# A change to a kernel

A Trainium2 kernel in raw Bass. Each change is traced through the code before it is run; then its result is given, and at the end why.

## The inputs

From the reference program:

~~~python
D_MODEL = 1024
BATCH = 1
SEQ = 2048
DEPTH = 2
DEC_BATCH = 8
DEC_SEQ = 1
PAST_LEN = 4096
PAGE_SIZE = 128
HEAD_DIM = 64
GROUP_W = D_MODEL // 4
CONV_W = GROUP_W
CONV_K = 3
RWKV_W = GROUP_W
RWKV_HEADS = RWKV_W // HEAD_DIM
LORA_W = 64
LORA_A = 64
RWKV_SHIFT_W = 3 * RWKV_W + LORA_W + LORA_A
MLA_HEADS = GROUP_W // HEAD_DIM
Q_RANK = 256
KV_RANK = 128
NOPE_DIM = 64
ROPE_DIM = 32
V_DIM = HEAD_DIM
MLA_W = MLA_HEADS * V_DIM
N_MEM = 256
MEM_HEADS = 4
MEM_W = MEM_HEADS * HEAD_DIM
D_MIX = CONV_W + RWKV_W + MLA_W + MEM_W
IN_SPLITS = (CONV_W, CONV_W, CONV_W, CONV_W, RWKV_SHIFT_W, RWKV_W, Q_RANK, KV_RANK, ROPE_DIM, MLA_W, MEM_W, MEM_W)
D_IN = 4 * CONV_W + RWKV_SHIFT_W + RWKV_W + Q_RANK + KV_RANK + ROPE_DIM + MLA_W + 2 * MEM_W
RWKV_SPLITS = (RWKV_W, RWKV_W, RWKV_W, LORA_W, LORA_A)
Q_BLOCK = 128
RMS_EPS = 1e-6
LNX_EPS = 64e-5
ROPE_BASE = 10000.0
DECAY_SCALE = 0.6065306597
MLA_SCALE = (NOPE_DIM + ROPE_DIM) ** -0.5
NEG_INF = -1e30
~~~

The reference program's inputs, by name, type and shape:

~~~text
x_prompt: float32 [1, 2048, 1024]
x_sample: float32 [8, 1, 1024]
cache_ckv: float32 [2, 320, 128, 128]
cache_krope: float32 [2, 320, 128, 32]
cache_mem_k: float32 [2, 8, 256, 4, 64]
cache_mem_v: float32 [2, 8, 256, 4, 64]
state_conv: float32 [2, 8, 2, 256]
state_rwkv_shift: float32 [2, 8, 896]
state_rwkv: float32 [2, 8, 4, 64, 64]
page_table: int32 [8, 32]
mem_prompt: float32 [1, 256, 1024]
pre_norm_g: float32 [2, 1024]
post_norm_g: float32 [2, 1024]
w_in: float32 [2, 1024, 3360]
w_out: float32 [2, 1024, 1024]
conv_w: float32 [2, 3, 256]
rwkv_mu: float32 [2, 896]
rwkv_w0: float32 [2, 256]
rwkv_w2: float32 [2, 64, 256]
rwkv_a0: float32 [2, 256]
rwkv_a2: float32 [2, 64, 256]
rwkv_k_k: float32 [2, 256]
rwkv_k_a: float32 [2, 256]
rwkv_r_k: float32 [2, 4, 64]
rwkv_lnx_g: float32 [2, 256]
rwkv_lnx_b: float32 [2, 256]
mla_q_norm_g: float32 [2, 256]
mla_w_uq: float32 [2, 256, 384]
mla_kv_norm_g: float32 [2, 128]
mla_w_uk: float32 [2, 128, 4, 64]
mla_w_uv: float32 [2, 128, 4, 64]
mem_norm_g: float32 [2, 1024]
w_mem_k: float32 [2, 1024, 256]
w_mem_v: float32 [2, 1024, 256]
~~~

## The kernel

This version passes the check below. Parts that the changes do not touch are left out, as marked.

~~~python
from contextlib import ExitStack
import concourse.bass as bass
import numpy as np
from concourse import mybir
F32 = mybir.dt.float32
BF16 = mybir.dt.bfloat16
I32 = mybir.dt.int32
ALU = mybir.AluOpType
ACT = mybir.ActivationFunctionType
AX = mybir.AxisListType.X
MULT, ADD, SUB, POW, MAX, MIN = ALU.mult, ALU.add, ALU.subtract, ALU.pow, ALU.max, ALU.min
P = 128
D = 1024
KD = D // P
L = 2
S = 2048
NS = 8
T = 256
NB = S // T
IT = NB + 1
# ... lines 21 to 27 left out
KC = 512
# ... lines 29 to 33 left out
STEPS = sum((b // 2 + 1) * 8 for b in range(NB))
# ... lines 35 to 60 left out
FMZ = 15 * 128
FMW = FMZ + KC
# ... lines 63 to 96 left out
class Block:
    def __init__(self, l, block, m=None, e=None):
        self.m, self.e = m, e
        self.l, self.block, self.prompt = l, block, block is not None
        self.px = l * (IT + 1) + block + 1 if self.prompt else l * (IT + 1)
        if self.prompt:
            self.it, self.ip, self.tok, self.n, self.tiles = l * IT + block, l * NB + block, block * T, T, 2
        else:
            self.it, self.n, self.tiles = l * IT + NB, NS, 1
class Sig:
    def __init__(self, ctx, nc, name, n, base=0):
        self.h, self.n, self.base = ctx.enter_context(nc.semaphore(name)), n, base
    def at(self, it, k):
        return it * self.n + (k + self.base)
def build_program(nc, a):
    ctx = ExitStack()
    with ctx:
        def sb(name, shape, dt=F32):
            return ctx.enter_context(nc.sbuf_tensor(name, shape, dt))
        begun = []
        def sig(name, n, base=0):
            s = Sig(ctx, nc, name, n, base)
# ... lines 119 to 121 left out
        cst = sb("cst", [P, NCONST])
# ... lines 123 to 164 left out
        Sm = sb("Sm", [P, 2, KC]); PT = sb("PT", [P, 2, 4, P]); OO = sb("OO", [P, 8, P]);
# ... lines 166 to 172 left out
        PP = [ctx.enter_context(nc.psum_tensor(f"bank{i}", [P, 512], F32)) for i in range(8)]
# ... lines 174 to 216 left out
        def K(name, n=None, m=P):
            w = dict(CONSTS)[name] if n is None else n
# ... lines 219 to 226 left out
        s_const = sig("const_loaded", 0)
# ... lines 228 to 360 left out
        s_qb = sig("memory_queries_spread", 2)
        s_dml = [sig(f"decode_memory_loaded{i}", 16 * 8) for i in range(2)]
        s_dmx = sig("memory_partition_max", 1)
        s_dmr = sig("memory_max", 1)
        s_dms = sig("memory_scores_shifted", 1)
        s_dme = sig("memory_exponentials", 1)
        s_dmo = sig("memory_values_done", 1)
        s_dmk = sig("first_memory_keys_used", 1)
        s_dm = sig("decode_memory_done", 1, base=1)
# ... lines 370 to 377 stand in the diff
        def steps_done(B):
            return steps_before(B.l, B.m, B.e) + (B.m + 1) * 8
        @blk.sync
        def _(sp):
            for s in begun:
                sp.sem_inc(s.h, 1)
# ... lines 384 to 402 stand in the diff
                rows("mu", a["rwkv_mu"][sl, :])
                rows("w0", a["rwkv_w0"][sl, :])
                rows("a0", a["rwkv_a0"][sl, :])
                rows("kk", a["rwkv_k_k"][sl, :])
                rows("ka", a["rwkv_k_a"][sl, :])
                rows("rk", a["rwkv_r_k"][sl].rearrange("a h d -> a (h d)"))
                rows("lg", a["rwkv_lnx_g"][sl, :])
                rows("lb", a["rwkv_lnx_b"][sl, :])
                rows("qn", a["mla_q_norm_g"][sl, :])
# ... lines 412 to 426 stand in the diff
                load_x(l * (IT + 1), S)
                put(postg[:, :], a["post_norm_g"][sl, :].broadcast_to([P, D]))
                put(wuq[:, :, :], a["mla_w_uq"][sl].rearrange("a (t p) n -> p (a t) n", p=P))
                put(wukn[:, :], a["mla_w_uk"][sl].rearrange("a r h d -> (a r) (h d)"))
# ... lines 431 to 482 stand in the diff
                        sp.dma_start(dmv[q][:, b, :, :], a["cache_mem_v"][sl, 4 * q + b].rearrange("a (t p) h d -> p (a t) (h d)", p=P)).then_inc(s_dml[q].h, 16)
            sp.wait_ge(s_od.h, L * IT * s_od.n + 1)
            sp.wait_ge(s_state.h, L * s_state.n + 1)
            sp.wait_ge(s_co.h, L * IT * s_co.n + 1)
            sp.wait_ge(s_mem["out"].h, L * s_mem["out"].n + 1)
        @blk.tensor
        def _(pe):
            def mm(out, lhsT, rhs, start=True, stop=True):
                return pe.matmul(out, lhsT, rhs, start=start, stop=stop, skip_group_check=True)
            def tr(out, in_, w):
# ... lines 493 to 499 stand in the diff
                        last = tr(PP[dt // 2][:, c:c + w], xn[0:w, dt * P:(dt + 1) * P], w)
                    last.then_inc(sig_out.h, k)
# ... lines 502 to 508 stand in the diff
                last.then_inc(s_xt.h, k)
            def halves(bank, n, parts=P):
                return PP[bank][0:parts, :].rearrange("p (a t) -> p a t", a=2)[:, :, 0:n]
            def project(B):
                it, n, w = B.it, B.n, min(B.n, P)
                for t, (g, i, c, f) in enumerate(TILES):
                    if B.prompt and i == 0:
                        pe.wait_ge(s_wi[g % 2].h, s_wi[g % 2].at(B.ip, loads_of_slot(g)))
# ... lines 517 to 520 left out
                        else:
                            pe.wait_ge(s_pv.h, s_pv.at(it, DVE_TILES.index(q) + 1))
                    if B.prompt:
                        for k in range(KD):
                            last = mm(PP[t % 4][0:f, 0:T + NS], win[:, g % 2, k, c:c + f], hT[:, k, :], k == 0, k == KD - 1)
                        last.then_inc(s_pj.h, 1)
                    if (t + 1 == NTILES) or TILES[t + 1][0] != g:
                        side = SIDE.get(GROUPS[g][0])
# ... lines 529 to 535 stand in the diff
                    for p in range(2):
                        last = mm(halves(bank, B.n)[:, p, :], w2a2[r0:r0 + 64, p * P:(p + 1) * P],
                                  pr[r0:r0 + 64, 6, 1:1 + B.n])
                last.then_inc(s_lo.h, 1)
            def key_norms(B):
                pe.wait_ge(s_sq.h, s_sq.at(B.it, 1))
                mm(halves(6, B.n), bones, T2[:, :, 0:B.n]).then_inc(s_sqd.h, 1)
            def latent_norms(B):
# ... lines 544 to 559 left out
            def latent_queries(B):
# ... lines 561 to 564 left out
                    cols = slice((h % 2) * T, (h % 2) * T + n)
                    if B.prompt:
                        last = mm(PP[4 + h // 2][0:NOPE, cols], wukn[:, h * NOPE:(h + 1) * NOPE], ckr[:, 0:n])
                    else:
                        last = mm(PP[4 + h // 2][:, cols], wukT[:, h, :], Q96[0:NOPE, h, 0:n])
                last.then_inc(s_ql.h, 1)
                for i in range(2):
                    last = mm(halves(6 + i, n, RD), K("rot", m=RD), qr[:, 2 * i:2 * i + 2, 0:n])
# ... lines 573 to 579 stand in the diff
                    last = tr(PP[5][0:w, j * P:j * P + P], ckr[:, j * P:j * P + w], P)
# ... lines 581 to 587 stand in the diff
                    last = tr(PP[6][0:w, j * RD:(j + 1) * RD], krr[:, j * P:j * P + w], RD)
                last.then_inc(s_kn.h, 1)
            SIDE = dict(ckv=lora, qd=key_norms, mq=latent_norms, cc=bonus, cb=queries, cg=latent_queries,
                        rg=latents, ag=rotary_rows)
            def rwkv_chunks(B):
                ip = B.ip
                pe.wait_ge(s_rt.h, s_rt.at(B.it, 1))
                pe.wait_ge(s_kvd.h, s_kvd.at(B.it, 1))
# ... lines 596 to 689 left out
            def attention(B, l, m, e):
                n0 = steps_before(l, m, e)
                def scores(kc, s):
                    h, j = s % NH, s % 8 // NH
                    if s >= 2:
                        pe.wait_ge(s_am.h, n0 + (kc * 8 + (s - 1)))
                    mm(PP[s % 2][:, :], Q96[:, h, j * P:(j + 1) * P],
                       keysT[:, h, bass.ds((kc + s // 8) * KC, KC)]).then_inc(s_as.h, 1)
                def turn(kc, s):
                    pe.wait_ge(s_ae.h, n0 + (kc * 8 + (s + 1)))
                    if s >= 2:
                        pe.wait_ge(s_ar.h, n0 + (kc * 8 + (s - 1)))
# ... lines 702 to 704 left out
                def values(kc, s):
                    pe.wait_ge(s_ar.h, n0 + (kc * 8 + (s + 1)))
                    pe.wait_ge(s_ao.h, n0 + (kc * 8 + max(s - 1, 0) + s_ao.base))
                    for i in range(4):
                        last = mm(PP[4 + s % 2][:, 0:R], PT[:, s % 2, i, :], ckvN[:, bass.ds(kc * 4 + i, 1), :],
                                  i == 0, i == 3)
                    last.then_inc(s_av.h, 1)
                def step(kc, ahead):
                    for s in range(8):
                        if s + 1 < 8 or ahead:
                            turn(kc, s + 1)
                        if s + 3 < 8 or ahead:
                            scores(kc, s + 3)
                        values(kc, s)
                scores(0, 0)
# ... lines 720 to 728 stand in the diff
                    group_norm(B, 0)
                    pe.wait_ge(s_hT.h, s_hT.at(B.px + 1, 2))
                    pe.wait_ge(s_on.h, s_on.at(B.ip, 1))
                    for j in range(2):
                        for h in range(NH):
                            last = tr(PP[6 + j][:, h * P:(h + 1) * P], OO[:, j * NH + h, :], P)
                    last.then_inc(s_ot.h, 1)
                    group_norm(B, 1)
# ... lines 737 to 809 left out
            def sample_rwkv(l):
                pe.wait_ge(s_pv.h, s_pv.at(l * IT + NB, len(DVE_TILES)))
# ... lines 812 to 815 left out
                    last.then_inc(s_sb.h, 1)
                for i in range(7):
                    tr(PP[4 + i // 4][0:NS, (i % 4) * P:(i % 4 + 1) * P], raw[:, i, :], P)
                for p in range(2):
                    last = tr(PP[7][0:NS, p * P:(p + 1) * P], u[:, p, 2:2 + NS], P)
                last.then_inc(s_sr.h, 1)
            def sample_attention(l):
                pe.wait_ge(s_dp.h, s_dp.at(l, 1))
# ... lines 824 to 830 stand in the diff
                    for i in range(4):
                        tr(PP[g % 2][:, i * P:(i + 1) * P], kvg[slot][:, 4 * g + i, :], P)
                    tr(PP[2 + g % 2][:, 0:P], krg[slot][:, g * P:(g + 1) * P], P).then_inc(s_dt.h, 1)
                def score(n, b, slot, g):
                    pe.wait_ge(s_dtr.h, n * 8 + (g + 1 + s_dtr.base))
                    o = PP[5 - slot]
                    mm(o[:, 16 * g:16 * g + 16], T2f[:, (g % 2) * P:(g % 2) * P + P], QR4[:, bass.ds(b, 1), :], True, False)
                    for i in range(4):
# ... lines 839 to 859 left out
                def step(i, k):
                    nxt = (i, 1) if k == 0 else (i + 1, 0)
                    turn(*nxt, 0, 4)
                    values(l * NS + i * 2 + k, k)
                    turn(*nxt, 4, 5)
                    turn_values(l * NS + i * 2 + k)
                    turn(*nxt, 5, 8)
                def spread_queries(p):
                    pe.wait_ge(s_qe.h, s_qe.at(l, p + 1))
                    for q in range(2):
                        last = mm(PP[6 + q][:, :], ones, xn[:, q * 512:(q + 1) * 512])
                    last.then_inc(s_qb.h, 1)
                turn(0, 0, 0, 2)
                spread_queries(0)
# ... lines 874 to 880 stand in the diff
                values(l * NS + NS - 1, 1)
                turn_values(l * NS + NS - 1)
            def sample_memory(l):
                pe.wait_ge(s_dme.h, s_dme.at(l, 1))
                mm(PP[7][:, 0:64], ones, Pb[:, 0:64])
                for b in range(NS):
                    for p in range(2):
                        for t in range(2):
                            c, w = (b * 2 + p) * 2, ((b // 4 * 2 + t) * 4 + b % 4) * 4 + 2 * p
# ... lines 890 to 897 stand in the diff
                pe.wait_ge(s_mw.h, s_mw.at(l, s_mw.n))
                pe.wait_ge(s_mem["hT"].h, s_mem["hT"].at(l, 1))
                wm = kv[:, 0:4096].rearrange("p (k n) -> p k n", k=KD)
                for j in range(2):
                    for k in range(KD):
                        last = mm(PP[4 + j][:, :], hT[:, k, j * P:(j + 1) * P], wm[:, k, :], k == 0, k == KD - 1)
                    last.then_inc(s_mem["kv"].h, 1)
                    if j == 0:
                        turn_x(l * (IT + 1), 0, 2)
                pe.wait_ge(s_mem["kvr"].h, s_mem["kvr"].at(l, 1))
                for p in range(2):
# ... lines 909 to 915 stand in the diff
                    tr(PP[0][:, i * NS:(i + 1) * NS], shn[:, i * P:(i + 1) * P], NS)
                for p in range(2):
                    tr(PP[0][:, 64 + 16 * p:80 + 16 * p], cvn[:, p * P:(p + 1) * P], 16)
# ... lines 919 to 925 stand in the diff
                turn_x(l * (IT + 1) + 1, 1)
                def block(B, m, e):
                    pe.wait_ge(s_hT.h, s_hT.at(B.px, 2))
                    project(B)
                    rwkv_chunks(B)
                    attention(B, l, m, e)
                    attention_out(B)
                    memory(B)
                    project_out(B)
# ... lines 935 to 941 stand in the diff
                group_norm(B, 0)
                group_norm(B, 1)
                sample_attention(l)
                attention_out(B)
                sample_memory(l)
                project_out(B)
        @blk.vector
        def _(v):
# ... lines 950 to 990 left out
            def rwkv_prepare(B):
# ... lines 992 to 1025 left out
                v.tensor_tensor(t1, t1, t2, MULT)
                drain()
                for p in range(2):
                    v.tensor_scalar(T2[:, p, 0:n], aa[:, p, 0:n], -1.0, V("ka", p), ADD, MULT)
                drain()
                v.scalar_tensor_tensor(kx, t2, 1.0, kx, ADD, MULT)
                drain()
                v.tensor_tensor(t2, rx, kx, MULT)
                drain()
# ... lines 1035 to 1041 stand in the diff
                    v.tensor_tensor(b_, b_, eN[:, :, :], MULT)
                    v.tensor_tensor(Kt[:, :, :], kx, eN[:, :, :], MULT)
                    tt = lambda t: t.rearrange("p a (j t) -> p a j t", j=2)
                    v.tensor_tensor(KR[:, :, :, 0, :], tt(T1[:, :, :]), tt(eK[:, :, :]), MULT)
                    last = v.tensor_tensor(KR[:, :, :, 1, :], tt(rx), tt(eP[:, :, :]), MULT)
                else:
                    drain()
                    last = v.tensor_copy(Ls[:, :, 0:n], t1)
                last.then_inc(s_rt.h, 1)
# ... lines 1051 to 1211 left out
                drain()
                v.tensor_tensor(y, y, bon[:, :, 0:n], ADD)
                drain()
                v.scalar_tensor_tensor(mix[:, 2:4, 0:n], mix[:, 2:4, 0:n], 0.5, y, MULT, MULT).then_inc(s_lvr.h, 1)
            def attention_begin(B):
                v.memset(ml[:, 0, :], -NEG)
                v.memset(ml[:, 1, :], 0.0)
                drain()
            def attention(B, l, m, e):
# ... lines 1221 to 1228 stand in the diff
                    drain()
                    v.tensor_reduce(ml[:, 2, u:u + 1], Sm[:, s % 2, :], AX, MAX)
                    drain()
                    v.scalar_tensor_tensor(ml[:, 3, u:u + 1], ml[:, 2, u:u + 1], -MLA_SCALE, ml[:, 0, u:u + 1], MULT, MIN).then_inc(s_an.h, 1)
                def sums(kc, s):
                    u = s % 8
                    v.wait_ge(s_ae.h, n0 + (kc * 8 + (s + 1)))
                    v.scalar_tensor_tensor(ml[:, 1, u:u + 1], ml[:, 1, u:u + 1], ml[:, 4, u:u + 1], ml[:, 5, u:u + 1], MULT, ADD)
                    v.tensor_copy(ml[:, 0, u:u + 1], ml[:, 3, u:u + 1])
                def accumulate(kc, s):
                    v.wait_ge(s_av.h, n0 + (kc * 8 + (s + 1) + s_av.base))
                    v.scalar_tensor_tensor(OO[:, s, :], OO[:, s, :], ml[:, 4, s:s + 1], PP[4 + s % 2][:, 0:R], MULT, ADD)\
                        .then_inc(s_ao.h, 1)
                def step(kc, ahead):
                    for s in range(8):
                        if s + 3 < 8 or ahead:
                            masked_max(kc, s + 3)
                        if s + 2 < 8 or ahead:
                            sums(kc, s + 2)
                        accumulate(kc, s)
                masked_max(0, 0)
                masked_max(0, 1)
                v.memset(OO[:, :, :], 0.0)
                sums(0, 0)
# ... lines 1253 to 1261 stand in the diff
                drain()
                v.tensor_tensor(OO[:, :, :], OO[:, :, :], scalars(ml[:, 2, :], P), MULT).then_inc(s_on.h, 1)
            def gate_attention(B):
                n = B.n
                v.wait_ge(s_uv.h, s_uv.at(B.it, 1))
                for p in range(2):
                    last = v.scalar_tensor_tensor(mix[:, 4 + p, 0:n], mix[:, 4 + p, 0:n], 0.5, PP[4 + p][:, 0:n], MULT, MULT)
                if B.prompt:
                    last.then_inc(s_uvr.h, 1)
# ... lines 1271 to 1313 left out
            def sample_rwkv(l):
# ... lines 1315 to 1319 left out
                for i in range(5):
# ... lines 1321 to 1323 left out
                    for q in range(2):
                        rows = PP[2 * (i % 2) + q][:, :].rearrange("p (a j) -> p a j", j=64)
                        s_ = S0[:, 8 * q:8 * q + 8, :]
                        w_ = SW[:, 8 * q:8 * q + 8, :]
                        if i == 0:
                            v.tensor_tensor(SD[:, 8 * q:8 * q + 8, :], s_, rows, MULT)
                        elif i == 1:
                            v.tensor_tensor(w_, s_, rows, MULT)
# ... lines 1332 to 1334 left out
                        elif i == 2:
                            v.tensor_tensor(w_, rows, scalars(sab[:, 8 * q:8 * q + 8], 64), MULT)
                            drain()
                            v.tensor_tensor(SD[:, 8 * q:8 * q + 8, :], SD[:, 8 * q:8 * q + 8, :], w_, SUB)
                        elif i == 3:
                            for b in range(4):
                                vb = pr[:, 4:6, 1 + 4 * q + b:2 + 4 * q + b].broadcast_to([P, 2, 64])
                                v.tensor_tensor(w_[:, 2 * b:2 * b + 2, :], rows[:, 2 * b:2 * b + 2, :], vb, MULT)
                            drain()
                            v.tensor_tensor(SD[:, 8 * q:8 * q + 8, :], SD[:, 8 * q:8 * q + 8, :], w_, ADD)
                        else:
                            v.tensor_tensor(w_, SD[:, 8 * q:8 * q + 8, :], rows, MULT)
# ... lines 1347 to 1364 left out
            def sample_attention(l):
# ... lines 1366 to 1387 left out
                def softmax_of(i, slot):
# ... lines 1389 to 1403 left out
                    v.tensor_tensor(st[:, 20:24], PP[6][:, 64:68], Pb[:, P:P + 4], ADD)
                    v.tensor_copy(dav, PP[6][0:NH, P:2 * P]).then_inc(s_dvc.h, 1)
                    drain()
                    v.reciprocal(st[:, 20:24], st[:, 20:24])
                    cn = ckr[:, bass.ds(b, 1)].broadcast_to([P, NH])
                    v.tensor_tensor(st[:, 24:28], Pb[:, P:P + 4], cn, MULT)
                    drain()
                    v.wait_ge(s_dvt.h, k + 1)
                    v.tensor_tensor(st[:, 24:28], st[:, 24:28], PP[6][:, 0:4], ADD)
# ... lines 1413 to 1419 stand in the diff
                v.tensor_copy(st[:, 47:48], st[:, 46:47]).then_inc(s_otr.h, 1)
                memory_scores(l, 1)
            def sample_memory(l):
                s4 = msc.rearrange("p (q t x) -> p q t x", q=2, t=2)
                x3 = lambda t: t.rearrange("p (q x) -> p q x", q=2)
                v.tensor_tensor(x3(mmx), s4[:, :, 0, :], s4[:, :, 1, :], MAX).then_inc(s_dmx.h, 1)
                v.wait_ge(s_dmr.h, s_dmr.at(l, 1))
                for t in range(2):
# ... lines 1428 to 1442 left out
                    v.tensor_tensor(t4, o4[H, :, :, h], rr, MULT)
                    drain()
                    mx = mix[H, 6:8, 0:NS].rearrange("p a b -> p b a")
                    v.scalar_tensor_tensor(mx, mx, 0.5, t4, MULT, MULT)
                drain()
                v.tensor_copy(st[:, 45:46], st[:, 46:47]).then_inc(s_dm.h, 1)
                v.tensor_copy(st[:, 47:48], st[:, 46:47]).then_inc(s_mix.h, 1)
            v.memset(st[:, 40:48], 0.0)
            v.memset(kv[:, 4096:10240], 0.0)
            v.memset(X0[:, :, :], 0.0)
# ... lines 1453 to 1459 stand in the diff
                v.memset(u[:, :, 0:2], 0.0)
                v.memset(BD[:, :, :], 0.0)
                drain()
                normalise_rows(s_mem["ss"], s_mem["xn"], s_mem["tp"], s_mem["pw"], s_mem["pr"], l, 2, P, 1)
                take_h(s_mem["tp"], s_mem["hT"], l, "mn", T)
                v.wait_ge(s_mem["kv"].h, s_mem["kv"].at(l, 2))
                for j in range(2):
                    v.tensor_copy(T1[:, j, :], PP[4 + j][:, 0:256])
                    last = v.tensor_copy(memV[:, j, :], PP[4 + j][:, 256:512])
# ... lines 1469 to 1520 left out
                gate_attention(B)
                drain()
                sample_memory(l)
                residual(B)
        @blk.scalar
        def _(act):
            act.wait_ge(s_mw.h, 32)
            act.dma_start(xres[0, S:S + NS, :], a["x_sample"][:, 0, :]).then_inc(s_xcopy.h, 16)
# ... lines 1529 to 1536 stand in the diff
                        act.activation(junk[0:w, j * D:(j + 1) * D], memx[0:w, j, :], ACT.Square, accum_out=st[0:w, j:j + 1]).then_inc(sums.h, k)
# ... lines 1538 to 1544 stand in the diff
                        act.dma_start(a["mem_v"][sl, j * P:(j + 1) * P, :].rearrange("a m c -> (a m) c"), memV[:, j, :]).then_inc(s_mem["out"].h, 16)
                def sum_squares(px, tiles=2, out=xn):
                    act.wait_ge(s_x.h, s_x.at(px, 16))
                    for j in range(tiles):
                        if j:
                            act.drain()
                        act.activation(out[:, 0:D], xin[:, j, :], ACT.Square, accum_out=st[:, j:j + 1]).then_inc(s_ss.h, 2 // tiles)
                    act.drain()
# ... lines 1553 to 1565 left out
                def begin(B):
# ... lines 1567 to 1651 left out
                    act.wait_ge(s_coe.h, s_coe.at(it, 1))
                    for out, src in ((a["ckv"], cko), (a["krope"], kro)):
                        if B.prompt:
                            o = out[sl, bass.ds(B.tok, T), :].rearrange("a (t p) c -> p (a t) c", p=P)
                            act.dma_start(o, src[:, :, :]).then_inc(s_co.h, 16)
                        else:
                            act.dma_start(out[sl, S:S + NS, :].rearrange("a p c -> p (a c)"), src[0:NS, 0, :]).then_inc(s_co.h, 16)
                    for i in range(4, 8):
# ... lines 1660 to 1666 stand in the diff
                        act.dma_start(wout[:, i % 2, :], src).then_inc(s_wo[i % 2].h, 16)
                def decode_output_weights(it, i0, i1):
                    for i in range(i0, i1):
                        k = OUT_ORDER[i]
                        act.dma_start(woutd[i], a["w_out"][sl, k * P:(k + 1) * P, :].rearrange("a p n -> (a p) n")).then_inc(s_wo[i % 2].h, 16)
                def finish(B):
                    it, w = B.it, min(B.n, P)
                    if B.prompt:
# ... lines 1675 to 1690 left out
                def block(B, m, e):
# ... lines 1692 to 1713 left out
                    def probs(kc, s):
                        u = s % 8
                        act.wait_ge(s_an.h, n0 + (kc * 8 + (s + 1)))
                        act.activation(Sm[:, s % 2, :], Sm[:, s % 2, :], ACT.Exp, bias=ml[:, 3, u:u + 1],
                                       scale=MLA_SCALE, accum_out=ml[:, 5, u:u + 1])
                        act.activation(ml[:, 4, u:u + 1], ml[:, 0, u:u + 1], ACT.Exp, bias=ml[:, 3, u:u + 1], scale=-1.0).then_inc(s_ae.h, 1)
                    def take(kc, s):
                        act.wait_ge(s_at.h, n0 + (kc * 8 + (s + 1) + s_at.base))
                        act.wait_ge(s_av.h, n0 + (kc * 8 + max(s - 1, 0) + s_av.base))
                        act.activation(PT[:, s % 2, :, :], PP[2 + s % 2][:, :].rearrange("p (a t) -> p a t", a=4), ACT.Copy).then_inc(s_ar.h, 1)
                    def step(kc, ahead):
                        for s in range(8):
                            if s + 1 < 8 or ahead:
# ... lines 1727 to 1735 stand in the diff
                        last = act.activation(OT[:, :, j * P:(j + 1) * P], PP[6 + j][:, :].rearrange("p (h t) -> p h t", h=NH), ACT.Copy)
                    last.then_inc(s_otr.h, 1)
                    for j in range(2):
                        act.wait_ge(s_mx.h, s_mx.at(ip, j + 1))
                        for q in range(4):
                            last = act.activation(Pm[j][:, q, :], PP[4 * j + q // 2][:, (q % 2) * T:(q % 2) * T + T], ACT.Exp,
                                                  bias=mst[j][1][:, q:q + 1], scale=MEM_SCALE, accum_out=mst[j][2][:, q:q + 1])
                        last.then_inc(s_me.h, 1)
# ... lines 1744 to 1747 left out
                        last.then_inc(s_mtr.h, 1)
                    variance_root(B)
                    finish(B)
                act.wait_ge(s_vr.h, s_vr.at(l, 1))
                act.mul(nvec[:, 0:2], V("w0", 0, 2), 0.5)
                act.mul(nvec[:, 2:4], V("a0", 0, 2), 0.5)
                act.drain()
                px = l * (IT + 1)
# ... lines 1756 to 1762 stand in the diff
                act.wait_ge(s_xt.h, s_xt.at(px, 2))
                normalise(px + 1, 0)
                act.wait_ge(s_mem["kv"].h, s_mem["kv"].at(l, 2))
                take_h(px, 0, slice(T, T + NS), 2)
                memory_out()
                take_h(px + 1, 0, tile_cols(0))
                normalise(px + 1, 1)
                take_h(px + 1, 1, tile_cols(1))
# ... lines 1771 to 1792 left out
                        act.activation(PT[:, g % 2, :, :], PP[g % 2][:, :].rearrange("p (a t) -> p a t", a=4), ACT.Copy)
                        act.activation(T2f[:, (g % 2) * P:(g % 2) * P + P], PP[2 + g % 2][:, 0:P], ACT.Copy).then_inc(s_dtr.h, 1)
                def exponentials(i, k):
                    act.wait_ge(s_dx.h, l * NS + i * 2 + (k + 1))
                    act.activation(Pb[:, 0:P + 4], T1f[:, 0:P + 4], ACT.Exp, scale=MLA_SCALE).then_inc(s_dxe.h, 1)
                def step(i, k):
                    nxt = (i, 1) if k == 0 else (i + 1, 0)
                    copies(*nxt, 0, 3)
# ... lines 1801 to 1812 stand in the diff
                act.wait_ge(s_dms.h, s_dms.at(l, 1))
                act.activation(Pb[:, 0:64], msc, ACT.Exp, scale=MEM_SCALE).then_inc(s_dme.h, 1)
                finish(B)
        @blk.gpsimd
        def _(pool):
            pool.memset(zero[:, :], 0)
            pool.memset(zerof[:, :], 0.0)
            pool.memset(mhalf[:, :], -0.5)
            pool.drain()
            pool.wait_ge(s_const.h, 32)
            with nc.allow_non_contiguous_dma(reason="page numbers"):
                for s in range(4):
                    pool.dma_start(pgi[s * NPG:(s + 1) * NPG, :], a["page_table"].rearrange("b n -> n b")).then_inc(s_pg.h, 16)
            pool.wait_ge(s_pg.h, 16 * 4)
            pool.tensor_copy(pgf[:, :], pgi[:, :])
            pool.drain()
# ... lines 1829 to 1835 stand in the diff
                    half = half.unsqueeze(2)
                pool.tensor_tensor(ap, ap, half.broadcast_to(list(ap.shape)), POW).then_inc(done.h, k)
# ... lines 1838 to 1844 stand in the diff
                    pool.tensor_scalar(st[:, 4 + j:5 + j], st[:, 4 + j:5 + j], 1.0 / D, EPS, MULT, ADD)
                    pool.drain()
                    pool.tensor_tensor(st[:, 4 + j:5 + j], st[:, 4 + j:5 + j], mhalf[:, :], POW).then_inc(s_xr.h, k)
            def out_roots(B):
# ... lines 1849 to 1855 stand in the diff
                x_roots(l * (IT + 1) + 1)
                def block(B, m, e):
                    x_roots(B.px + 1)
                    out_roots(B)
                prompt_loop(lambda: pool, block, l)
                B = Block(l, None)
                pool.tensor_copy(idx[:, :], pgf[:, :])
                pool.drain()
                pool.tensor_scalar(pgf[:, :], pgf[:, :], float(NPHYS * 4), None, ADD)
                pool.drain()
                def gather(b):
                    if b == 0:
                        pool.wait_ge(s_rt.h, s_rt.at(l * IT + NB, 1))
                    elif b == 1:
                        pool.wait_ge(s_pj.h, s_pj.at(l * NB + NB - 1, NTILES))
# ... lines 1871 to 1892 left out
_OUTS = [("xres", (L + 1, S + T, D)), ("ckv", (L, S + NS, R)), ("krope", (L, S + NS, RD)),
         ("mem_k", (L, NM, 256)), ("mem_v", (L, NM, 256)), ("conv_p", (L, 2, 256)), ("conv_s", (L, NS, 2, 256)),
         ("shift_p", (L, 896)), ("shift_s", (L, NS, 896)), ("st_p", (L, NH, HD, HD)), ("st_s", (L, NS, NH, HD, HD))]
def kernel(**inputs):
# ... lines 1897 to 1904 left out
    arrays["fm"] = np.where(c <= q + FMZ, 0.0, NEG).astype(ml_dtypes.bfloat16)
# ... lines 1906 to 1912 left out
    return (g["xres"][L, :S][None], g["xres"][L, S:S + NS][:, None],
            g["ckv"][:, :S][:, None], g["ckv"][:, S:][:, :, None],
            g["krope"][:, :S][:, None], g["krope"][:, S:][:, :, None],
            g["mem_k"].reshape(L, 1, NM, NH, HD), g["mem_v"].reshape(L, 1, NM, NH, HD),
            g["conv_p"][:, None], g["conv_s"], g["shift_p"][:, None], g["shift_s"],
            g["st_p"][:, None], g["st_s"])
~~~

## The check

Each version is built for the chip and then run in the instruction-level simulator with its race detector on. The run must end, and the outputs must be finite and agree with the reference within bounds. A version can fail by a data race, a semaphore race, a deadlock, NaN or inf, wrong values, a read of memory that it has not written, or a refusal by the build. The simulator fills memory that was never written with NaN and refuses most reads of bytes that still belong to an earlier tile.

## Change 1, to the kernel above

~~~diff
--- before.py
+++ after.py
@@ -370,8 +370,8 @@
         xres, csd = a["xres"], a["cs"]
         blk = ctx.enter_context(nc.Block())
         def prompt_loop(eng, body, l):
-            with eng().Fori(0, NB // 2) as m:
-                with eng().Fori(0, 2) as e:
+            for m in range(NB // 2):
+                for e in range(2):
                     body(Block(l, m * 2 + e, m, e), m, e)
         def steps_before(l, m, e):
             return l * STEPS + (m + e) * (m + 1) * 8
@@ -384,19 +384,17 @@
             sp.dma_start(cst[:, :], a["cst"]).then_inc(s_const.h, 16)
             sp.dma_start(fmask[:, :], a["fm"]).then_inc(s_const.h, 16)
             sp.wait_ge(s_const.h, 32)
-            with sp.Fori(0, L) as l:
+            for l in range(L):
                 sl = bass.ds(l, 1)
                 count = [0]
                 def put(dst, src):
                     sp.dma_start(dst, src).then_inc(s_lw.h, 16)
                     count[0] += 16
-                sp.wait_ge(s_const.h, 32)
                 sp.wait_ge(s_dv.h, s_dv.at(l, 0))
                 sp.dma_start(memx, a["mem_prompt"][0].rearrange("(t p) d -> p t d", p=P)).then_inc(s_mtl.h, 16)
                 def rows(name, src):
                     n = dict(VECS)[name]
                     sp.dma_start(vecrow[VOFF[name]:VOFF[name] + n, :], src.rearrange("a (n p) -> (a n) p", p=P)).then_inc(s_lvl.h, 16)
-                sp.wait_ge(s_const.h, 32)
                 sp.wait_ge(s_vr.h, s_vr.at(l, 0))
                 rows("pre", a["pre_norm_g"][sl, :])
                 rows("conv", a["conv_w"][sl].rearrange("a k c -> a (k c)"))
@@ -412,15 +410,12 @@
                 rows("kn", a["mla_kv_norm_g"][sl, :])
                 rows("mn", a["mem_norm_g"][sl, :])
                 wm = kv[:, 0:4096].rearrange("p (k n) -> p k n", k=KD)
-                sp.wait_ge(s_const.h, 32)
                 sp.wait_ge(s_dm.h, s_dm.at(l, 0))
                 sp.dma_start(wm[:, :, 0:256], a["w_mem_k"][sl].rearrange("a (k p) n -> p (a k) n", p=P)).then_inc(s_mw.h, 16)
                 sp.dma_start(wm[:, :, 256:512], a["w_mem_v"][sl].rearrange("a (k p) n -> p (a k) n", p=P)).then_inc(s_mw.h, 16)
-                sp.wait_ge(s_const.h, 32)
                 sp.wait_ge(s_od.h, s_od.at(l * IT, 0))
                 def load_x(px, tok):
                     sp.wait_ge(s_xn.h, s_xn.at(px, 0))
-                    sp.wait_ge(s_const.h, 32)
                     src = xres[sl, bass.ds(tok, T), :].rearrange("a (t p) d -> p (a t) d", p=P)
                     sp.dma_start(xin[:, :, :], src).then_inc(s_x.h, 16)
                 sp.wait_ge(s_xcopy.h, 32 + 16 * L)
@@ -431,52 +426,44 @@
                 put(wuv[:, :], a["mla_w_uv"][sl].rearrange("a r h d -> (a r) (h d)"))
                 put(w2a2[0:64, :], a["rwkv_w2"][sl].rearrange("a r c -> (a r) c"))
                 put(w2a2[64:128, :], a["rwkv_a2"][sl].rearrange("a r c -> (a r) c"))
-                sp.wait_ge(s_const.h, 32)
                 sp.wait_ge(s_state.h, s_state.at(l, 0))
                 put(shn[:, :], a["state_rwkv_shift"][sl].rearrange("a b c -> (a b) c"))
                 put(cvn[:, :], a["state_conv"][sl].rearrange("a b k c -> (a b k) c"))
                 assert count[0] == s_lw.n
-                with sp.If(l == 0):
+                if l == 0:
                     sp.wait_ge(s_xcopy.h, 32 + 16 * L)
                     sp.dma_start(xres[0, T:S, :], a["x_prompt"][0, T:S, :]).then_inc(s_xrest.h, 16)
                 sp.wait_ge(s_xrest.h, 16)
                 def block(B):
                     it, tok, n = B.it, (B.tok if B.prompt else S), B.n
-                    sp.wait_ge(s_const.h, 32)
                     sp.wait_ge(s_kvd.h, s_kvd.at(it, 0))
                     dst = cs[:, :, 0:n]
                     sp.dma_start(dst, csd[:, :, bass.ds(tok, n)].rearrange("c p t -> p c t")).then_inc(s_cs.h, 16)
                     if not B.prompt:
-                        sp.wait_ge(s_const.h, 32)
                         sp.wait_ge(s_od.h, s_od.at(it, 0))
                         sp.dma_start(xin[0:n, 0, :], xres[sl, tok:tok + n, :].rearrange("a p d -> p (a d)")).then_inc(s_xl.h, 16)
                         return
                     for g, (_, c0, w) in enumerate(GROUPS):
                         if g == 6:
-                            sp.wait_ge(s_const.h, 32)
                             sp.wait_ge(s_od.h, s_od.at(it, 0))
                             load_x(B.px + 1, tok + T)
-                        sp.wait_ge(s_const.h, 32)
                         sp.wait_ge(s_pj.h, s_pj.at(B.ip, 0 if g < 2 else LAST[g - 2] + 1))
                         src = a["w_in"][sl, :, c0:c0 + w].rearrange("a (k p) n -> p (a k) n", p=P)
                         for k0, k1 in ([(0, KD)] if c0 else [(1, KD), (0, 1)]):
                             sp.dma_start(win[:, g % 2, k0:k1, 0:w], src[:, k0:k1, :]).then_inc(s_wi[g % 2].h, 16)
                 def prompt_block(B, m, e):
                     block(B)
-                    sp.wait_ge(s_const.h, 32)
                     sp.wait_ge(s_xn.h, s_xn.at(B.px + 1, 2))
                     src = xres[sl, bass.ds(B.tok, T), :].rearrange("a (t p) d -> p (a t) d", p=P)
                     sp.dma_start(xin[:, :, :], src).then_inc(s_xl.h, 16)
                 prompt_loop(lambda: sp, prompt_block, l)
                 block(Block(l, None))
-                sp.wait_ge(s_const.h, 32)
                 sp.wait_ge(s_rt.h, s_rt.at(l * IT + NB, 1))
                 for b in range(NS):
                     sp.dma_start(S0[:, 2 * b:2 * b + 2, :],
                                  a["state_rwkv"][sl, b].rearrange("a (p h) i j -> (h i) (a p) j", p=2)).then_inc(s_sl.h, 16)
                 for q in range(2):
                     if q:
-                        sp.wait_ge(s_const.h, 32)
                         sp.wait_ge(s_dv.h, s_dv.at(l, NS - 1))
                     for b in range(4):
                         sp.dma_start(dmk[q][:, b, :, :], a["cache_mem_k"][sl, 4 * q + b].rearrange("a (t p) h d -> p (a t) (h d)", p=P)).then_inc(s_dml[q].h, 16)
@@ -493,7 +480,6 @@
                 return pe.transpose(out, in_, ident[0:w, 0:w])
             def transpose_rows(sig_in, sig_out, it, tiles, w, k):
                 for j in range(tiles):
-                    pe.wait_ge(s_const.h, 32)
                     pe.wait_ge(sig_in.h, sig_in.at(it, j + 1))
                     for dt in range(KD):
                         c = (dt % 2) * T + j * P
@@ -502,7 +488,6 @@
             def turn_x(px, j, k=1):
                 if j:
                     pe.wait_ge(s_hT.h, s_hT.at(px, j))
-                pe.wait_ge(s_const.h, 32)
                 pe.wait_ge(s_xn.h, s_xn.at(px, j + k))
                 for dt in range(KD):
                     last = tr(PP[6 + dt // 4][:, (dt % 4) * P:(dt % 4 + 1) * P], xn[:, dt * P:(dt + 1) * P], P)
@@ -529,7 +514,6 @@
                         if side:
                             side(B)
             def lora(B):
-                pe.wait_ge(s_const.h, 32)
                 pe.wait_ge(s_of.h, s_of.at(B.it, 0))
                 pe.wait_ge(s_th.h, s_th.at(B.it, 1))
                 for r0, bank in ((0, 4), (64, 5)):
@@ -573,7 +557,6 @@
                 last.then_inc(s_ql.h, 1)
             def latents(B):
                 w = min(B.n, P)
-                pe.wait_ge(s_const.h, 32)
                 pe.wait_ge(s_qla.h, s_qla.at(B.it, 1))
                 mm(PP[4][0:RD, 0:B.n], K("rot", m=RD), krr[:, 0:B.n]).then_inc(s_kr.h, 1)
                 for j in range(B.tiles):
@@ -581,7 +564,6 @@
                 last.then_inc(s_kr.h, 1)
             def rotary_rows(B):
                 w = min(B.n, P)
-                pe.wait_ge(s_const.h, 32)
                 pe.wait_ge(s_qlr.h, s_qlr.at(B.it, 1))
                 pe.wait_ge(s_krr.h, s_krr.at(B.it, 1))
                 for j in range(B.tiles):
@@ -720,9 +702,8 @@
                 scores(0, 1)
                 turn(0, 0)
                 scores(0, 2)
-                with pe.If(m > 0):
-                    with pe.Fori(0, m) as kc:
-                        step(kc, True)
+                for kc in range(m):
+                    step(kc, True)
                 step(m, False)
             def attention_out(B):
                 if B.prompt:
@@ -824,7 +805,6 @@
                 mm(PP[4][:, 0:32], K("rep", m=RD), qr2[:, :, 0:NS])
                 mm(PP[4][:, 64:96], ones, T1f[:, 0:32], True, False)
                 mm(PP[4][:, 64:96], ones[0:RD, :], T3f[0:RD, 0:32], False, True).then_inc(s_dq.h, 1)
-                pe.wait_ge(s_const.h, 32)
                 pe.wait_ge(s_dqr.h, s_dqr.at(l, 1))
                 def keys(n, slot, g):
                     pe.wait_ge(s_dtr.h, n * 8 + (max(g - 1, 0) + s_dtr.base))
@@ -874,7 +854,7 @@
                 turn(0, 0, 2, 5)
                 spread_queries(1)
                 turn(0, 0, 5, 8)
-                with pe.Fori(0, NS // 2 - 1) as i:
+                for i in range(NS // 2 - 1):
                     step(i, 0)
                     step(i, 1)
                 step(NS // 2 - 1, 0)
@@ -890,8 +870,7 @@
                             last = mm(PP[6][:, c:c + 2], dmv[b // 4][:, b % 4, t, p * P:(p + 1) * P], Pb[:, w:w + 2], t == 0, t == 1)
                 last.then_inc(s_dmo.h, 1)
             pe.wait_ge(s_const.h, 32)
-            with pe.Fori(0, L) as l:
-                pe.wait_ge(s_const.h, 32)
+            for l in range(L):
                 pe.wait_ge(s_lvl.h, s_lvl.at(l, s_lvl.n))
                 mm(PP[7][:, 0:NVEC], vecrow[:, :], ident[0:NVEC, 0:NVEC]).then_inc(s_vt.h, 1)
                 transpose_rows(s_mem["xn"], s_mem["tp"], l, 2, P, 1)
@@ -909,7 +888,6 @@
                     for j in range(2):
                         last = tr(PP[1][:, p * T + j * P:p * T + (j + 1) * P], T1[:, j, p * P:(p + 1) * P], P)
                 last.then_inc(s_mem["kt"].h, 1)
-                pe.wait_ge(s_const.h, 32)
                 pe.wait_ge(s_lw.h, s_lw.at(l, s_lw.n))
                 mm(PP[0][:, 0:NS], shn[:, 0:P], ident[0:NS, 0:NS])
                 for i in range(1, 7):
@@ -919,7 +897,6 @@
                 for h in range(NH):
                     last = tr(PP[2][0:64, h * P:(h + 1) * P], wukn[:, h * 64:(h + 1) * 64], P)
                 last.then_inc(s_wt.h, 1)
-                pe.wait_ge(s_const.h, 32)
                 pe.wait_ge(s_hT.h, s_hT.at(l * (IT + 1), 2))
                 turn_x(l * (IT + 1) + 1, 0)
                 pe.wait_ge(s_wr.h, s_wr.at(l, 1))
@@ -935,7 +912,6 @@
                 prompt_loop(lambda: pe, block, l)
                 B = Block(l, None)
                 prompt_states(l)
-                pe.wait_ge(s_const.h, 32)
                 pe.wait_ge(s_fpr.h, s_fpr.at(l, 1))
                 project(B)
                 sample_rwkv(l)
@@ -1035,7 +1011,6 @@
                 v.tensor_tensor(t2, t2, scalars(V("rk", 0, 2), n), MULT).then_inc(s_bo.h, 1)
                 b_ = Bp[:, :, 0:n]
                 v.tensor_tensor(b_, t1, a_, MULT)
-                v.wait_ge(s_const.h, 32)
                 v.wait_ge(s_dec.h, s_dec.at(it, 1))
                 if B.prompt:
                     drain()
@@ -1221,8 +1196,7 @@
                 n0 = steps_before(l, m, e)
                 def masked_max(kc, s):
                     u, j = s % 8, s % 8 // NH
-                    o = nc.s_assert_within(FMZ - 128 * j + (kc + s // 8 - m) * KC - e * T, 0, FMZ,
-                                           skip_runtime_bounds_check_because="the step is at most m")
+                    o = FMZ - 128 * j + (kc + s // 8 - m) * KC - e * T
                     v.wait_ge(s_at.h, n0 + (kc * 8 + max(s - 1, 0) + s_at.base))
                     v.wait_ge(s_as.h, n0 + (kc * 8 + (s + 1)))
                     v.tensor_tensor(Sm[:, s % 2, :], PP[s % 2][:, :], fmask[:, bass.ds(o, KC)], ADD).then_inc(s_am.h, 1)
@@ -1253,9 +1227,8 @@
                 masked_max(0, 2)
                 sums(0, 1)
                 drain()
-                with v.If(m > 0):
-                    with v.Fori(0, m) as kc:
-                        step(kc, True)
+                for kc in range(m):
+                    step(kc, True)
                 step(m, False)
                 drain()
                 v.reciprocal(ml[:, 2, :], ml[:, 1, :])
@@ -1413,7 +1386,7 @@
                     drain()
                     v.tensor_tensor(OT[:, :, bass.ds(b, 1)], st[:, 24:28].unsqueeze(2), st[:, 20:24].unsqueeze(2), MULT)
                     drain()
-                with v.Fori(0, NS // 2) as i:
+                for i in range(NS // 2):
                     softmax_of(i, 0)
                     softmax_of(i, 1)
                 drain()
@@ -1453,7 +1426,7 @@
             v.memset(SA[:, :, :], 0.0)
             drain()
             v.wait_ge(s_const.h, 32)
-            with v.Fori(0, L) as l:
+            for l in range(L):
                 v.wait_ge(s_vt.h, s_vt.at(l, 1))
                 v.tensor_copy(vec[:, :], PP[7][:, 0:NVEC]).then_inc(s_vr.h, 1)
                 v.memset(pr[:, :, 0:1], 0.0)
@@ -1529,8 +1502,9 @@
             act.dma_start(xres[0, 0:T, :], a["x_prompt"][0, 0:T, :]).then_inc(s_xcopy.h, 16)
             for l in range(L):
                 act.dma_start(xres[l, S + NS:S + T, :], a["x_prompt"][0, 0:T - NS, :]).then_inc(s_xcopy.h, 16)
+            ctx.enter_context(nc.allow_non_contiguous_dma(reason="rows of small states"))
             act.wait_ge(s_const.h, 32)
-            with nc.allow_non_contiguous_dma(reason="rows of small states"), act.Fori(0, L) as l:
+            for l in range(L):
                 sl, sn = bass.ds(l, 1), bass.ds(l + 1, 1)
                 def squares(sums, it, tiles, w, k):
                     for j in range(tiles):
@@ -1538,7 +1512,6 @@
                 act.wait_ge(s_mtl.h, s_mtl.at(l, 16))
                 squares(s_mem["ss"], l, 2, P, 1)
                 def memory_out():
-                    act.wait_ge(s_const.h, 32)
                     act.wait_ge(s_mem["kvr"].h, s_mem["kvr"].at(l, 1))
                     for j in range(2):
                         act.dma_start(a["mem_k"][sl, j * P:(j + 1) * P, :].rearrange("a m c -> (a m) c"), T1[:, j, :]).then_inc(s_mem["out"].h, 16)
@@ -1660,7 +1633,6 @@
                         gate(i)
                 def output_weights(it, k0, k1):
                     for i in range(k0, k1):
-                        act.wait_ge(s_const.h, 32)
                         act.wait_ge(s_wou.h, s_wou.at(it, max(i - 1, 0)))
                         k = OUT_ORDER[i]
                         src = a["w_out"][sl, k * P:(k + 1) * P, :].rearrange("a p n -> (a p) n")
@@ -1727,9 +1699,8 @@
                                 probs(kc, s + 1)
                             take(kc, s)
                     probs(0, 0)
-                    with act.If(m > 0):
-                        with act.Fori(0, m) as kc:
-                            step(kc, True)
+                    for kc in range(m):
+                        step(kc, True)
                     step(m, False)
                     act.wait_ge(s_ot.h, s_ot.at(ip, 1))
                     for j in range(2):
@@ -1756,7 +1727,6 @@
                 act.wait_ge(s_mem["tp"].h, s_mem["tp"].at(l, 2))
                 sum_squares(px, 1, junk)
                 normalise(px, 0, 2)
-                act.wait_ge(s_const.h, 32)
                 act.wait_ge(s_xn.h, s_xn.at(px, 2))
                 act.dma_start(xin[:, :, :], xres[sl, 0:T, :].rearrange("a (t p) d -> p (a t) d", p=P)).then_inc(s_x.h, 16)
                 sum_squares(px + 1, 2, junk)
@@ -1801,12 +1771,11 @@
                     exponentials(i, k)
                     copies(*nxt, 3, 8)
                 copies(0, 0, 0, 8)
-                with act.Fori(0, NS // 2 - 1) as i:
+                for i in range(NS // 2 - 1):
                     step(i, 0)
                     step(i, 1)
                 step(NS // 2 - 1, 0)
                 exponentials(NS // 2 - 1, 1)
-                act.wait_ge(s_const.h, 32)
                 act.wait_ge(s_dv.h, s_dv.at(l, NS))
                 act.wait_ge(s_dmk.h, s_dmk.at(l, 1))
                 decode_output_weights(B.it, 2, 8)
@@ -1829,7 +1798,6 @@
             pool.tensor_scalar(pgf[:, :], pgf[:, :], 4.0, K("sub"), MULT, ADD)
             pool.drain()
             def root(want, done, it, n, ap, k=1):
-                pool.wait_ge(s_const.h, 32)
                 pool.wait_ge(want.h, want.at(it, n))
                 half = mhalf[0:ap.shape[0], :]
                 if len(ap.shape) == 3:
@@ -1838,7 +1806,6 @@
             def x_roots(px, tiles=2):
                 k = 2 // tiles
                 for j in range(tiles):
-                    pool.wait_ge(s_const.h, 32)
                     pool.wait_ge(s_ss.h, s_ss.at(px, j + k))
                     pool.tensor_tensor(st[:, 4 + j:5 + j], st[:, j:j + 1], zerof[:, 0:1], ADD)
                     pool.drain()
@@ -1849,7 +1816,7 @@
                 w, k = min(B.n, P), 2 // B.tiles
                 for j in range(B.tiles):
                     root(s_pw, s_pr, B.it, (j + 1) * k, st[0:w, 32 + j:33 + j], k)
-            with pool.Fori(0, L) as l:
+            for l in range(L):
                 for j in range(2):
                     root(s_mem["pw"], s_mem["pr"], l, j + 1, st[:, 4 + j:5 + j])
                 x_roots(l * (IT + 1), 1)
~~~

### Trace

1. Diff order.
   - `prompt_loop`: two `Fori` become `range`; `m`, `e` become integers on every engine that calls it.
   - Sync: `Fori(0, L)` becomes `range(L)`, `sp.If(l == 0)` becomes `if`, and the repeated `s_const` waits go. The waits beside them (`s_dv`, `s_vr`, `s_dm`, `s_od`, `s_xn`, `s_state`, `s_kvd`, `s_pj`, `s_rt`) stay.
   - Tensor: the same for `l`, for `kc` in `attention` and for `i` in `sample_attention`; inner `s_const` waits go.
   - Vector: one `s_const` wait goes, `s_assert_within` becomes an integer `o`, and the `kc`, `i` and `l` loops unroll.
   - Scalar: the non-contiguous permission moves to `ctx.enter_context`; the `l`, `kc` and `i` loops unroll; `s_const` waits go.
   - Pool: `l` unrolls; two `s_const` waits go.
   - No buffer, bank, shape or increment is altered.

2. Does a removed `s_const` wait order anything? The semaphore gets 16 from each of two DMAs, `cst` and `fmask`, so 32 is its full count; every printed wait on it asks 32. Sync keeps `sp.wait_ge(s_const.h, 32)` before its loop. Tensor keeps `pe.wait_ge(s_const.h, 32)`, vector `v.wait_ge(s_const.h, 32)`, scalar `act.wait_ge(s_const.h, 32)` and pool `pool.wait_ge(s_const.h, 32)`, each on the same queue before its `for l`. No printed line lowers the semaphore. Each removed wait therefore asks for a value its own engine has already seen, and removes no edge. The Trainium skill's DMA page says only the full increment means that all the data has landed, and the kept waits ask for exactly that.

3. Was a removed wait acting as a fence between its neighbours, for instance in `rwkv_prepare`? There `v.tensor_tensor(b_, t1, a_, MULT)` was followed by the `s_const` wait and still is followed by `v.wait_ge(s_dec.h, s_dec.at(it, 1))`. A wait satisfied at once is a sequencer matter and does not flush the datapath. The readers that follow are `drain()` on the prompt path and again `drain()` before `v.tensor_copy(Ls...)` on the other path. The drain, not the wait, separates `b_` from its next use.

4. The first-trip waits. `s_dm.at(0, 0)` is 0*1 + (0 + 1) = 1, since `s_dm` has `base=1`. Sync first runs `for s in begun: sp.sem_inc(s.h, 1)`, which supplies this 1 to the signals in `begun`. For l=1 the value is 2, which needs `v.tensor_copy(st[:, 45:46], ...)` of layer 0 with its `then_inc(s_dm.h, 1)`. The register form produced the same numbers. Which others have base 1 is in left-out lines; the final `L * IT * s_od.n + 1` fits base 1 for `s_od`, and `s_state`, `s_co` and `s_mem["out"]` end the same way. Could an initial 1 be met by a different increment? The owner increments only later in the same chain, and the change moves neither. Values and their sources match the old execution.

5. The prompt loops by hand. NB = 8, so m is 0..3 and e is 0..1. Blocks run 0, 1, 2, ..., 7: m=0,e=0 gives 0; m=1,e=1 gives 3; m=3,e=1 gives 7. `steps_before(l, m, e)` is l*STEPS + (m+e)*(m+1)*8: for block 0 it is 0, block 1 is 8, block 2 is 16, block 3 is 32, block 7 is 4*4*8 = 128. STEPS is (1+1+2+2+3+3+4+4)*8 = 160, and 128 + 32 = 160. All five engines use the same sequence.

6. `attention` at m=0: the old `If(m > 0)` skipped the loop, and `range(0)` skips it too; then `step(m, False)` runs. At m=3 the loop gives kc = 0, 1, 2 with ahead, then `step(3, False)`. Tensor, vector and scalar have the same trip counts, so `s_as`, `s_am`, `s_ae`, `s_at`, `s_ar`, `s_av` and `s_ao` each advance 32 in that block.

7. With integers, a slice is bounded at once, so are all inside? For `o = FMZ - 128 * j + (kc + s // 8 - m) * KC - e * T`, FMZ is 1920. The smallest is kc=0, m=3, j=1, e=1: 1920 - 128 - 1536 - 256 = 0. The largest is j=0, kc + s//8 = m, e=0: 1920, ending at 2432 = FMW. In `step` the lookahead reaches s=10, but only with ahead, so kc + 1 is at most m. The dropped assertion was a bound, and the integers satisfy it.

8. Other slices. `keysT[:, h, bass.ds((kc + s // 8) * KC, KC)]` ends at most at 3*512 + 512 = 2048. `ckvN` index `kc * 4 + i` is at most 15. The load in block 7 is `load_x(B.px + 1, tok + T)`: tokens 2048 to 2304, and `xres` has S+T = 2304 rows. `bass.ds(l + 1, 1)` is at most 2 of L+1 = 3. The widths of `keysT` and `ckvN` are declared in left-out lines; the old program already reached these addresses at run time.

9. The decode loops. NS // 2 - 1 = 3, so `step(i, 0)`, `step(i, 1)` run for i = 0, 1, 2, and nxt of (2, 1) is (3, 0). Then `step(3, 0)` goes to (3, 1), and the tail handles `values(l * NS + 7, 1)`. Vector runs i = 0..3 with two slots, eight softmaxes. Sample count and parity agree.

10. Does Python state built once now misbehave when built twice? `count = [0]` is inside the loop and is reset, so `assert count[0] == s_lw.n` sees the same sum each trip. Helpers such as `memory_out`, `block` and `gather` are defined inside the trip and called there, so `l` and `sl` are bound to that trip. `if l == 0` issues the `xrest` DMA once, and the wait is a fixed 16, so layer 1 passes it. The pool addition to `pgf` of `NPHYS * 4` runs after the copy to `idx` on each trip, as before.

11. Is `ctx.enter_context(nc.allow_non_contiguous_dma(...))` legal here? `blk` was entered on the same stack earlier, so this permission is left first at the end. It covers at least the scalar body it covered before; the pool's nested `with` asks for the same permission. The scalar DMAs that precede it were also outside the old `with`.

12. Does anything else grow? Memory is unchanged; only instruction text grows, by up to sixteen copies of a block. The executed stream is the old one without loop control and without idle waits. The left-out parts use `l`, `m` and `e` in ways that cannot be checked; none is assumed to demand a register.

13. Weighing: every trip count, wait value and slice agrees with the rolled program, and each removed wait repeats one its engine has already passed. The riskiest new access is the `fmask` slice now formed from plain integers, closed by `o = FMZ - 128 * j + (kc + s // 8 - m) * KC - e * T` lying in 0..1920. What remains is a builder objection or a register use in unprinted lines. The forecast is a pass.

Verdict before the run: it passes the check (chance of passing: 87 in 100).

### Result

The version passed the check. It also gave the right result on a Trainium2 chip.

## Why change 1 passed

A near version failed with a data race:

~~~text
RaceCondition: Single-core race (core 0)
READ(cst) without proper synchronization with prior op WRITE(cst) that updates const_loaded to 16, but this READ only waited on const_loaded >= 0. The prior op is SDMA packets on HWDGE queue of SP (qSPDynamicHW) engines 0,1,2,3,4,5,6,7,8,9,10,11,12,13,14,15 (#0 on engine 0).
Prior Instruction I-70 :  SP DMACopy out=[dt.float32@cst_set:[[2277, 128], [1, 2277]]] in=[dt.float32@in_cst_set:[[2277, 128], [1, 2277]]] queue=qSPDynamicHW mode=Copy oob_is_err=True cce_op=AluOpType.bypass single_packet=False ant_dge_precooked=True  update:S[const_loaded]+=16
[cut]
~~~

From that version to this one:

~~~diff
--- before.py
+++ after.py
@@ -384,4 +384,5 @@
             sp.dma_start(cst[:, :], a["cst"]).then_inc(s_const.h, 16)
             sp.dma_start(fmask[:, :], a["fm"]).then_inc(s_const.h, 16)
+            sp.wait_ge(s_const.h, 32)
             for l in range(L):
                 sl = bass.ds(l, 1)
@@ -869,4 +870,5 @@
                             last = mm(PP[6][:, c:c + 2], dmv[b // 4][:, b % 4, t, p * P:(p + 1) * P], Pb[:, w:w + 2], t == 0, t == 1)
                 last.then_inc(s_dmo.h, 1)
+            pe.wait_ge(s_const.h, 32)
             for l in range(L):
                 pe.wait_ge(s_lvl.h, s_lvl.at(l, s_lvl.n))
@@ -1424,4 +1426,5 @@
             v.memset(SA[:, :, :], 0.0)
             drain()
+            v.wait_ge(s_const.h, 32)
             for l in range(L):
                 v.wait_ge(s_vt.h, s_vt.at(l, 1))
@@ -1501,4 +1504,5 @@
                 act.dma_start(xres[l, S + NS:S + T, :], a["x_prompt"][0, 0:T - NS, :]).then_inc(s_xcopy.h, 16)
             ctx.enter_context(nc.allow_non_contiguous_dma(reason="rows of small states"))
+            act.wait_ge(s_const.h, 32)
             for l in range(L):
                 sl, sn = bass.ds(l, 1), bass.ds(l + 1, 1)
@@ -1785,4 +1789,5 @@
             pool.memset(mhalf[:, :], -0.5)
             pool.drain()
+            pool.wait_ge(s_const.h, 32)
             with nc.allow_non_contiguous_dma(reason="page numbers"):
                 for s in range(4):
~~~

The place easiest to break is the clean-up of `s_const` waits. The old loop bodies asked `wait_ge(s_const.h, 32)` again and again; this version drops those. What remains is one wait per engine ahead of its `for l`: `sp`, `pe`, `v` and `act` just before the loop, `pool` before the page-table DMAs and `K("sub")`. After it nothing printed lowers the semaphore, so each removed wait repeated a value its queue had already passed.

The near version lacks exactly those five lines. Its message reports a READ of `cst` that "only waited on const_loaded >= 0" against the SP DMA I-70, which adds 16. The reader is cut from the message; likely it is a tensor, vector or pool access through a constant such as `K("rot")` or `K("sub")`. The sync queue shows no read of `cst`.

The read in the near version waited for no count at all; that the wait must ask the full count is from the Trainium skill's DMA page: with two DMAs in flight on one semaphore, intermediate values prove nothing, and only the full count means landed. Here that is 16 + 16 = 32, which every kept wait asks.

The unrolling keeps trip counts and addresses: `o` runs from 0 to 1920, and 1920 + 512 = 2432 = `FMW`.

The trace in hindsight. The forecast was right. Step 2 decided it: it found the five kept waits and the full count of 32, the very lines the near version lacks. The recounts hold: `STEPS` 160, block 7 starting at 128, 32 steps at m=3, `xres` ending at row 2304. Step 13 ranked the `fmask` slice as the riskiest place, while the near run points to the waits of step 2.

Steps 8 and 12 left the widths of `keysT` and `ckvN` and the uses of `l`, `m`, `e` in unprinted lines open. Step 5's "All five engines use the same sequence" also rests on them for vector and scalar. The build and simulator pass settles these doubts for this version; the correct chip run is separate evidence.

To carry over. To carry over: when repeated waits on a load-once semaphore are removed while loops are unrolled, check that each engine reading the loaded data is still ordered, before its first read, after a wait for the full DMA count: one on its own queue, as here, or another engine's that it follows through a later wait.
